# A change to a kernel

A Trainium2 kernel in raw Bass. Each change is traced through the code before it is run; then its result is given, and at the end why.

## The inputs

From the reference program:

~~~python
D_MODEL = 1024
BATCH = 1
SEQ = 256
DEPTH = 2
DEC_BATCH = 8
DEC_SEQ = 1
PAST_LEN = 2048
PAGE_SIZE = 128
MIX_WIDTH = D_MODEL
HG_WIDTH = 3 * D_MODEL // 8
HG_DK = 64
HG_DV = 64
HG_HEADS = HG_WIDTH // HG_DV
RET_WIDTH = 3 * D_MODEL // 8
RET_DV = 64
RET_HEADS = RET_WIDTH // RET_DV
RET_DK = RET_DV // 2
RET_QK = RET_HEADS * RET_DK
S5_WIDTH = MIX_WIDTH - HG_WIDTH - RET_WIDTH
S5_GROUP = 16
S5_GROUPS = S5_WIDTH // S5_GROUP
S5_STATE = 64
D_FF = 4 * D_MODEL
IN_WIDTH = 4 * HG_WIDTH + 2 * RET_QK + 2 * RET_WIDTH + S5_WIDTH
CHUNK = 16
ROPE_BASE = 10000.0
EPS = 1e-5
ALPHA = (2.0 * DEPTH) ** 0.25
BETA = (8.0 * DEPTH) ** -0.25
kernel_name = "hymba_hgrn2_retnet_s5_deepnorm_step"
~~~

The reference program's inputs, by name, type and shape:

~~~text
x_prompt: float32 [1, 256, 1024]
x_sample: float32 [8, 1, 1024]
state_hgrn: float32 [2, 8, 6, 64, 64]
state_ret: float32 [2, 8, 6, 32, 64]
state_s5_re: float32 [2, 8, 16, 64]
state_s5_im: float32 [2, 8, 16, 64]
w_in: float32 [2, 1024, 2944]
hgrn_lb_logits: float32 [2, 384]
hgrn_norm_w: float32 [2, 64]
ret_norm_w: float32 [2, 384]
s5_log_dt: float32 [2, 16]
s5_a_re: float32 [2, 16, 64]
s5_a_im: float32 [2, 16, 64]
s5_b_re: float32 [2, 16, 64, 16]
s5_b_im: float32 [2, 16, 64, 16]
s5_c_re: float32 [2, 16, 16, 64]
s5_c_im: float32 [2, 16, 16, 64]
s5_d: float32 [2, 256]
s5_glu_w: float32 [2, 256, 256]
s5_glu_b: float32 [2, 256]
w_out: float32 [2, 1024, 1024]
ln1_w: float32 [2, 1024]
ln1_b: float32 [2, 1024]
w_up: float32 [2, 1024, 4096]
w_down: float32 [2, 4096, 1024]
ln2_w: float32 [2, 1024]
ln2_b: float32 [2, 1024]
~~~

## The kernel

This version passes the check below. Parts that the changes do not touch are left out, as marked.

~~~python
from contextlib import ExitStack
import numpy as np
import concourse.bass as bass
from concourse import mybir
ALU = mybir.AluOpType
ACT = mybir.ActivationFunctionType
F32 = mybir.dt.float32
F32R = mybir.dt.float32r
U8 = mybir.dt.uint8
DEPTH = 2
D_MODEL = 1024
SEQ = 256
NSAMP = 8
PAST_LEN = 2048
T = SEQ + NSAMP
KT = D_MODEL // 128
# ... lines 17 to 30 left out
SU, HF, HQ, HI, RQ, RK, RV, HGT, RG = 0, 2, 5, 8, 11, 13, 15, 18, 21
# ... lines 32 to 53 left out
PV = {}
# ... lines 55 to 65 left out
    _at += _n
N_CV = _at
MATS = 512 + 512 + 512 + 512
PLAN = [{c: [] for c in range(N_CHUNKS)} for _ in range(DEPTH)]
def _plan(step, *names, layers=range(DEPTH)):
    for layer in layers:
        PLAN[layer][step] += names
S5_FROM = (11, 2)
LATER = (2, 0)
FIRST_LEVEL = (9, 8)
TABLES_AT = DOWN_B
TABLE_PIECES = [UP_A + 4, UP_A + 8] + [DOWN_A + _c for _c in (2, 4, 5, 6, 8, 9, 10, 12, 13, 14)] + [UP_B + _c for _c in range(1, 15)]
WIDE = T + 2
PIECES = (2, 3, 3, 2, 2, 2, 2, 2, 2)
TABLE_STEPS = len(PIECES)
FIRST_UNITS = 10
ROT_AT = 4
_plan(10, *[("s5_tab_in", 0, _t) for _t in range(4)], layers=(0,))
_plan(11, *[("s5_tab_near", 0, _h) for _h in range(2)], layers=(0,))
for _l in range(DEPTH):
    _plan(S5_FROM[_l], ("s5_sel",), layers=(_l,))
    _plan(S5_FROM[_l] + 1, ("s5_in", 0), layers=(_l,))
    _plan(S5_FROM[_l] + 2, ("s5_in", 1), layers=(_l,))
    _plan((14, 5)[_l], ("s5_in_sample",), layers=(_l,))
for _l in range(DEPTH):
    _s = LATER[_l]
    _plan(FIRST_LEVEL[_l] - 1, ("hg_first", 0), ("hg_first", 1), layers=(_l,))
    _plan(FIRST_LEVEL[_l], ("hg_first", 2), layers=(_l,))
    for _r in range(1, 7):
        _plan(8 + _s + _r, *[("hg_level", _r, _h) for _h in range(2)], layers=(_l,))
    _plan(11, ("tr_hi", 0), ("tr_hi", 1), ("tr_hi_sample",), ("tr_hk_sample",), layers=(_l,))
    _plan((14, 5)[_l], ("s5_out", 0), layers=(_l,))
    _plan((15, 6)[_l], ("s5_out", 1), layers=(_l,))
    _plan((15, 7)[_l], ("s5_out_sample",), layers=(_l,))
    for _f in range(3):
        _plan(13 + _s + _f, ("hg_kv", _f), layers=(_l,))
    _plan((18, 10)[_l], ("glu", 0), ("glu", 1), layers=(_l,))
    _plan(15 + _s, ("hg_far", 0), ("hg_far", 1), layers=(_l,))
    _plan(16, ("tr_rk", 0), ("tr_rk", 1), ("ret_score", 0), ("ret_score", 1), layers=(_l,))
    _plan(16 + _s, ("tr_hkd", 0), ("tr_hkd", 1), layers=(_l,))
    _plan(17, ("ret_score", 2), ("ret_score", 3), layers=(_l,))
    _plan(18, ("tr_rv_sample",), ("tr_rk_sample",), ("tr_rv", 0), ("tr_rv", 1), ("ret_score", 4), ("ret_score", 5), layers=(_l,))
    _plan(17 + _s, ("hg_o_sample",), ("hg_o", 0), ("hg_o", 1), ("hg_o", 2), ("hg_state",), layers=(_l,))
    _plan(19 + _s, ("hg_ms",), layers=(_l,))
    if _l:
        _plan(21, ("hg_rs", 0), ("hg_rs", 1), ("hg_rs", 2), layers=(_l,))
_plan(20, ("ret_kv", 0), ("ret_kv", 1), ("ret_o", 0), ("ret_o", 1), ("ret_o", 2), ("ret_state",))
_plan(21, ("ret_o_sample",))
_plan(22, ("ret_mu", 0), ("ret_mu", 1), ("ret_mu", 2))
_plan(22, ("hg_rs", 0), ("hg_rs", 1), ("hg_rs", 2), layers=(0,))
_plan(OUT0, ("ret_var",), ("ret_rs", 0), ("ret_rs", 1), ("ret_rs", 2))
_plan(DOWN_B + 5, ("ln2_shift", 0), ("ln2_shift", 1))
SUMMED = KT - 2
_plan(DOWN_B + 13, ("ln2_mu", "sum"))
_plan(N_CHUNKS - 1, ("ln2_mu", KT - 2), ("ln2_sq", "sum"), ("ln2_sq", KT - 2), ("ln2_mu", KT - 1), ("ln2_sq", KT - 1))
_plan(OUT0 + 2, ("ln1_shift", 0))
_plan(OUT0 + 3, ("ln1_shift", 1))
_plan(OUT0 + 6, ("ln1_sq", 0), ("ln1_sq", 1), ("ln1_mu", 2), ("ln1_sq", 2))
_plan(OUT0 + 7, ("ln1_mu", 3), ("ln1_sq", 3))
BEHIND_SEVEN = 4
_plan(UP_A, *[(_n, _k) for _k in range(4, KT) for _n in ("ln1_mu", "ln1_sq")])
for _l in range(DEPTH - 1):
    _plan(TABLES_AT, *[("s5_tab_in", _l + 1, _t) for _t in range(4)], layers=(_l,))
    _plan(TABLES_AT + 1, *[("s5_tab_near", _l + 1, _h) for _h in range(2)], layers=(_l,))
UNITS_OF = {"s5_out": lambda u: [],
            **{_n + "_shift": lambda u: [u[:1]] if u[1] == 0 else [] for _n in ("ln1", "ln2")},
            "ln1_mu": lambda u: [u[:1]] if u[1] == 2 else [],
            "ln1_sq": lambda u: [u[:1]] if u[1] == 0 else [],
            **{"ln2_" + _n: lambda u: [u[:1]] if u[1] == "sum" else [] for _n in ("mu", "sq")},
            "hg_first": lambda u: [("hg_level", 0, h) for h in range(2)] if u[1] == 0 else []}
UNIT_ORDER = [(_l, u) for _l in range(DEPTH) for c in range(N_CHUNKS) for u in PLAN[_l][c] for u in UNITS_OF.get(u[0], lambda u: [u])(u)]
UNIT_AT = {u: n for n, u in enumerate(UNIT_ORDER)}
BY_ROW_TILE = ("hg_level", "hg_far", "ret_score")
UNITS_DONE = {}
for _at in UNIT_ORDER:
    if _at[1][0] not in BY_ROW_TILE:
        UNITS_DONE[_at] = len(UNITS_DONE) + 1
MIX_BANKS = 4
UNSPLIT = ((0, 1, 2, 3, 4, 5, 6, 7, 8, 9, 10, 11, 12, 13, 14, 15, 16, 17, 18, 19, 20, 21, 23, 24, 25), (12, 13, 14, 15, 16, 17, 18, 19, 20, 21, 22, 23, 24, 25))
SPLIT = [_n % N_CHUNKS not in UNSPLIT[_n // N_CHUNKS] for _n in range(DEPTH * N_CHUNKS)]
FIRST_SPLIT = [min(_c for _c in range(N_CHUNKS) if _c not in UNSPLIT[_l]) for _l in range(DEPTH)]
BY_POOL = 3
BLOCK = 32
PACKED_LEVELS = 5
def build(nc, xT, weights, vectors, matrices, constants, level_masks, state_hg, state_rt, state_s5,
          y_out, hg_p_out, rt_p_out, s5_p_out, hg_s_out, rt_s_out, s5_s_out):
    with ExitStack() as ctx:
        def sb(name, shape, dt=F32):
            return ctx.enter_context(nc.sbuf_tensor(name, shape, dt))
        def sem(name):
            return ctx.enter_context(nc.semaphore(name))
        w_raw = sb("w_raw", [128, RAW_SLOTS, CHUNK])
        w_high = sb("w_high", [128, SPLIT_SLOTS, CHUNK], F32R)
        w_low = sb("w_low", [128, SPLIT_SLOTS, CHUNK], F32R)
        a_high = sb("a_high", [128, KT, T], F32R)
        a_low = sb("a_low", [128, KT, T], F32R)
        X1 = sb("X1", [128, KT, T])
        MIX = sb("MIX", [128, KT, T])
        rot = sb("rot", [128, 2, S5_TILES, S5_CHUNKS])
        mag_step = sb("mag_step", [128, S5_TILES, S5_CHUNKS])
        s5_near = sb("s5_near", [128, S5_TILES, 128])
        consts = sb("consts", [128, N_CV])
        masks = sb("masks", [128, PACKED_LEVELS, BLOCK], U8)
        vecs = sb("vecs", [128, DEPTH, N_PV])
        mats = sb("mats", [128, MATS])
        s5x0 = sb("s5x0", [128, DEPTH, 2, S5_TILES, NSAMP])
        Cs = sb("Cs", [128, S5_TILES, 32])
        s5xs = sb("s5xs", [128, 2, S5_TILES, NSAMP])
        s5fin = sb("s5fin", [128, 2, S5_TILES])
        par = sb("par", [128, 20, S5_TILES])
        low = sb("low", [128, 8, HG_FT])
        st_p = sb("st_p", [128, 5, DV])
        S_hg = sb("S_hg", [128, HG_FT, NSAMP, DV])
        S_rt = sb("S_rt", [128, 2, NSAMP, DV])
        near = sb("near", [128, 2, HG_FT, 2, 128])
        near_packed = sb("near_packed", [128, 2, 2 * HG_FT, BLOCK])
        V_tok = sb("V_tok", [128, 2, 2, 384])
        head_sd = sb("head_sd", [128, 2, 3, HEADS])
        with ExitStack() as residual_stream:
            X = residual_stream.enter_context(nc.sbuf_tensor("X", [128, KT, T], F32))
            with ExitStack() as mixers:
                def msb(name, shape, dt=F32):
                    return mixers.enter_context(nc.sbuf_tensor(name, shape, dt))
                scratch = msb("scratch", [128, 8448])
                Kg = msb("Kg", [128, HG_FT, T])
                Qg = msb("Qg", [128, HG_FT, T])
                Fg = msb("Fg", [128, HG_FT, SEQ])
                Fs = msb("Fs", [128, HG_FT, NSAMP])
                U = msb("U", [128, 2, T])
                QR = msb("QR", [128, 2, T])
                KR = msb("KR", [128, 2, T])
                late = msb("late", [128, 5760])
        with ExitStack() as mlp:
            def fsb(name, shape, dt=F32):
                return mlp.enter_context(nc.sbuf_tensor(name, shape, dt))
            pre_x = fsb("pre_x", [128, KT * T], F32R)
            h_high = fsb("h_high", [128, FF_HALF, T], F32R)
            h_low = fsb("h_low", [128, FF_HALF, T], F32R)
            relu = fsb("relu", [128, 2, T])
            h_full = fsb("h_full", [128, 2, T])
            pre_a = fsb("pre_a", [128, KT + 2, WIDE], F32R)
            row_sums = fsb("row_sums", [128, 2, 2])
        def flat(a, b):
            return scratch[:, a:b]
        tab_in = late[:, 0:2048].rearrange("p (j r n) -> p j r n", j=S5_TILES, r=2)
        tab_out = late[:, 2048:4608].rearrange("p (r j d c) -> p r j d c", r=2, j=S5_TILES, d=S5_STEP + 1)
        gates = late[:, 0:1584].rearrange("p (a b) -> p a b", a=6)
        v_own = [x.rearrange("p (a b) -> p a b", a=NSAMP) for x in (late[0:NSAMP, 1584:2608], late[0:NSAMP, 2608:3632], scratch[0:NSAMP, 3584:4608])]
        V_OWN = (0, 1, 0, 1, 0, 2)
        vs_tok = late[0:NSAMP, 4608:5376].rearrange("p (a b) -> p a b", a=2)
        ks_tok = late[0:NSAMP, 5376:5760]
        kr_tok = late[0:NSAMP, 3632:3888]
        P1, P2, P3 = flat(0, 512), flat(512, 1024), flat(1024, 1536)
        U_step = flat(1536, 2048).rearrange("p (q s k) -> p q s k", q=4, s=2)
        s5_end = flat(2048, 3072).rearrange("p (r j k) -> p r j k", r=2, j=S5_TILES)
        s5tmp = flat(0, 256).rearrange("p (i r j t) -> p i r j t", i=2, r=2, j=S5_TILES)
        U_wide = flat(8192, 8256).rearrange("p (h q t) -> p h q t", h=2, q=4)
        kt_hg = flat(0, 768).rearrange("p (a b) -> p a b", a=2)
        far = flat(768, 1536).rearrange("p (a b c) -> p a b c", a=2, b=3)
        kt_rt = flat(3072, 3584).rearrange("p (a b) -> p a b", a=2)
        qs_rt = flat(2048, 3072).rearrange("p (a b v) -> p a b v", a=2, b=NSAMP)
        qdec = [flat(3072 + 1536 * i, 3840 + 1536 * i).rearrange("p (a b) -> p a b", a=3) for i in range(2)]
        kdec = [flat(3840 + 1536 * i, 4608 + 1536 * i).rearrange("p (a b) -> p a b", a=3) for i in range(2)]
# ... lines 229 to 236 left out
        sq0 = flat(KT * T, KT * T + T)
        sq_r = flat(KT * T + T, KT * T + 2 * T)
        ln1_shift, ln1_d, ln1_rs = (late[:, 4874 + T * i:4874 + T * i + T] for i in range(3))
# ... lines 240 to 321 left out
        xc2_ready = sem("xc2_ready")
# ... lines 323 to 325 left out
        mean2_ready = sem("mean2_ready")
        mean2_copied = sem("mean2_copied")
# ... lines 328 to 337 left out
        dve_step = sem("dve_step")
# ... lines 339 to 409 left out
        def _(sp):
# ... lines 411 to 417 left out
            for m in range(0, KT, 2):
                sp.wait_ge(y_ready, m + 2)
                sp.dma_start(y_out[:, m:m + 2, :], X[:, m:m + 2, :]).then_inc(outs["y"], 16)
            sp.wait_ge(outs["y"], 16 * KT // 2)
        @block.gpsimd
        def _(pool):
# ... lines 424 to 453 left out
            for l in range(DEPTH):
# ... lines 455 to 481 left out
                def centre():
                    pool.wait_ge(mean2_copied, l + 1)
                    for m in range(BY_POOL, KT):
                        pool.wait_ge(xc2_ready, 8 * l + m + 1)
                        pool.tensor_tensor(X[:, m, :], X[:, m, :], ln1_d, ALU.subtract).then_inc(pool_centred, 1)
# ... lines 487 to 499 left out
        def _(pe):
# ... lines 501 to 806 left out
            def ln2_shift(l, u):
                partial_mean(l, u, raw2_ready, 3 * l + u[1] + 1, X, 0, 1)
# ... lines 809 to 819 left out
            def ln2_mu(l, u):
                summed_mean(l, u, xsum2_ready, relu[:, 0, :], xc2_ready, X)
            def ln2_sq(l, u):
                summed_mean(l, u, sqsum2_ready, relu[:, 1, :], xsq2_ready, X1)
            units = dict(s5_tab_in=s5_tab_in, s5_tab_near=s5_tab_near, s5_sel=s5_sel, s5_in=s5_in, s5_in_sample=s5_in_sample, s5_out=s5_out, s5_out_sample=s5_out_sample, tr_hi=tr_hi, tr_hi_sample=tr_hi_sample,
# ... lines 825 to 827 left out
                         ret_var=ret_var, hg_rs=hg_rs, ret_rs=ret_rs, ln1_shift=ln1_shift_, ln1_mu=ln1_mu, ln1_sq=ln1_sq, ln2_shift=ln2_shift, ln2_mu=ln2_mu, ln2_sq=ln2_sq)
            def dense(l, c, kks):
# ... lines 830 to 841 left out
                if not SPLIT[n]:
                    for kk in kks:
# ... lines 844 to 855 left out
                        x = MIX if c >= OUT0 else X
# ... lines 857 to 910 left out
        def _(act):
            def tile(l, c):
                return dense_tile(act, l, c)
            def got(l, name):
                wait_unit(act, l, name)
                return bank(l, name), unit_freed(l, name)
            def copied(s, n, freed):
                act.wait_ge(s, n)
                act.sem_inc(freed, 1)
# ... lines 920 to 934 left out
            def table_copies(l, lx, part):
                if part == 0:
                    for t in range(4):
                        b, fu = got(l, ("s5_tab_in", lx, t))
                        act.activation(tab_in[:, 2 * t:2 * t + 2, :, :], b[:, :].rearrange("p (j r n) -> p j r n", j=2, r=2), ACT.Copy).then_inc(tab_ready, 1)
                        copied(tab_ready, 12 * lx + t + 1, fu)
                else:
                    for h in range(2):
                        b, fu = got(l, ("s5_tab_near", lx, h))
# ... lines 944 to 947 left out
                        copied(tab_ready, 12 * lx + 4 * h + 8, fu)
            def near_top(l, r):
                n = 32 if r == 5 else 64
                for h in range(2):
                    b, fu = got(l, ("hg_level", r, h))
# ... lines 953 to 955 left out
                    copied(near_top_ready, 10 * l + (2 * h + 2 if r == 5 else 9 + h), fu)
# ... lines 957 to 962 left out
            def gate_sigmoid(l, i):
                p, _ = tile(l, HGT + i)
                act.activation(gates[:, i, :], p, ACT.Sigmoid).then_inc(gsig_ready, 1)
            def mixer_work(l, c):
                if HF < c <= HF + 3:
# ... lines 968 to 972 left out
                    copied(sig_ready, 6 * l + 2 * i + 2, fr)
# ... lines 974 to 981 left out
                elif SU < c <= SU + 2:
# ... lines 983 to 985 left out
                    copied(u_ready, 2 * l + i + 1, fr)
                elif HI < c <= HI + 3:
# ... lines 988 to 990 left out
                    copied(v_ready, 6 * l + i + 1, fr)
                elif RQ < c <= RQ + 4:
# ... lines 993 to 996 left out
                    copied(rqk_ready, 4 * l + i + 1, fr)
                elif RV < c <= RV + 3:
# ... lines 999 to 1001 left out
                    copied(v_ready, 6 * l + 3 + i + 1, fr)
# ... lines 1003 to 1023 left out
                if c == S5_FROM[l] + 1:
                    b, fu = got(l, ("s5_sel",))
                    act.activation(U_step, b[:, :].rearrange("p (q s k) -> p q s k", q=4, s=2), ACT.Copy).then_inc(ustep_ready, 1)
                    copied(ustep_ready, l + 1, fu)
                if c == 12:
                    act.wait_ge(table_ready, l + 1)
                    for t in range(2):
                        b, fu = got(l, ("tr_hi", t))
                        act.activation(V_tok[:, t, 0, :], b[:, 0:384], ACT.Copy).then_inc(vtok_ready, 1)
                        copied(vtok_ready, 4 * l + t + 1, fu)
                    b, fu = got(l, ("tr_hi_sample",))
                    act.activation(vs_tok[:, 0, :], b[0:NSAMP, 0:384], ACT.Copy).then_inc(vs_ready, 1)
                    copied(vs_ready, 2 * l + 1, fu)
                    b, fu = got(l, ("tr_hk_sample",))
                    act.activation(ks_tok, b[0:NSAMP, 0:384], ACT.Copy).then_inc(ks_ready, 1)
                    copied(ks_ready, 2 * l + 1, fu)
# ... lines 1040 to 1042 left out
                if c == (19, 11)[l]:
                    for m in range(2):
                        b, fu = got(l, ("glu", m))
                        act.activation(gel[:, m, :], b[:, 0:T], ACT.Sigmoid, bias=pv(l, "glu_b")[:, m:m + 1]).then_inc(gel_ready, 1)
                        copied(gel_ready, 3 * l + m + 2, fu)
                if c == 16 + s:
                    for h in range(2):
                        b, fu = got(l, ("hg_far", h))
                        act.activation(far[:, h, :, :], b[:, 0:384].rearrange("p (a b) -> p a b", a=3), ACT.Copy).then_inc(far_ready, 1)
                        copied(far_ready, 2 * l + h + 1, fu)
                if c == 17 + s:
                    for t in range(2):
                        b, fu = got(l, ("tr_hkd", t))
                        act.activation(kt_hg[:, t, :], b[:, 0:384], ACT.Copy).then_inc(kt_ready, 1)
                        copied(kt_ready, 2 * l + t + 1, fu)
                if c == 18 + s:
                    b, fu = got(l, ("hg_o_sample",))
# ... lines 1060 to 1064 left out
                    copied(ohg_copied, 7 * l + 4, fu)
                    for ft in range(3):
                        b, fu = got(l, ("hg_o", ft))
                        act.activation(MIX[:, ft, 0:SEQ], b[:, 0:SEQ], ACT.Copy).then_inc(ohg_copied, 1)
                        copied(ohg_copied, 7 * l + 4 + ft + 1, fu)
                        act.activation(head_sq[:, ft, :], MIX[:, ft, :], ACT.Square).then_inc(hsq_ready, 1)
                    b, fu = got(l, ("hg_state",))
# ... lines 1072 to 1075 left out
                    copied(stp_ready, 3 * l + 1, fu)
                if c == 19:
                    b, fu = got(l, ("tr_rv_sample",))
                    act.activation(vs_tok[:, 1, :], b[0:NSAMP, 0:384], ACT.Copy).then_inc(vs_ready, 1)
                    copied(vs_ready, 2 * l + 2, fu)
                    b, fu = got(l, ("tr_rk_sample",))
                    act.activation(kr_tok, b[0:NSAMP, 0:256], ACT.Copy).then_inc(ks_ready, 1)
                    copied(ks_ready, 2 * l + 2, fu)
                    for t in range(2):
                        b, fu = got(l, ("tr_rv", t))
                        act.activation(V_tok[:, t, 1, :], b[:, 0:384], ACT.Copy).then_inc(vtok_ready, 1)
                        copied(vtok_ready, 4 * l + 2 + t + 1, fu)
                if c == 20 + s:
                    head_root(l, ("hg_ms",), 0, hsd_ready)
                if c == 21:
                    for ft in range(3):
                        b, fu = got(l, ("ret_o", ft))
                        act.activation(MIX[:, 3 + ft, 0:SEQ], b[:, 0:SEQ], ACT.Copy).then_inc(ort_copied, 1)
                        copied(ort_copied, 11 * l + ft + 1, fu)
                    b, fu = got(l, ("ret_state",))
                    act.activation(st_p[:, 3, :], b[:, 0:64], ACT.Copy).then_inc(stp_ready, 1)
                    act.activation(st_p[0:64, 4, :], b[0:64, 64:128], ACT.Copy).then_inc(stp_ready, 1)
                    copied(stp_ready, 3 * l + 3, fu)
                if c == 22:
                    b, fu = got(l, ("ret_o_sample",))
                    pq = b[:, 0:32].rearrange("p (i b h) -> p i b h", i=2, b=4)
                    for hp in range(2):
                        for bb in range(2):
                            dst = MIX[64 * hp:64 * hp + 64, 3:6, SEQ:T].rearrange("p f (b c) -> p f b c", c=2)[:, :, :, bb]
                            src = pq[64 * bb:64 * bb + 64, :, :, :]
                            act.activation(dst[:, 0:2, :], src[:, 0, :, hp::2].rearrange("p b h -> p h b"), ACT.Copy).then_inc(ort_copied, 1)
                            act.activation(dst[:, 2, :], src[:, 1, :, hp], ACT.Copy).then_inc(ort_copied, 1)
                    copied(ort_copied, 11 * l + 11, fu)
                if c == 23:
                    for ft in range(3):
                        act.wait_ge(orc_ready, 3 * l + ft + 1)
                        act.activation(head_sq[:, 3 + ft, :], MIX[:, 3 + ft, :], ACT.Square).then_inc(rsq_ready, 1)
            def head_root(l, name, w, ready):
                b, fu = got(l, name)
                act.activation(head_sd[:, w, 0:2, :], b[:, 0:12].rearrange("p (t h) -> p t h", t=2), ACT.Sqrt, scale=1.0 / 64, bias=cv("eps")).then_inc(ready, 1)
                act.activation(head_sd[0:NSAMP, w, 2, :], b[0:NSAMP, 12:18], ACT.Sqrt, scale=1.0 / 64, bias=cv("eps")[0:NSAMP]).then_inc(ready, 1)
                copied(ready, 2 * l + 2, fu)
            def split_a(l, m, ready, n):
                act.wait_ge(ready, n)
                act.activation(a_high[:, m, :], MIX[:, m, :], ACT.Copy).then_inc(ahigh_ready, 1)
            def mixer_end(l):
                act.wait_ge(chunk_done, l * N_CHUNKS + N_IN)
                for i in (0, 1, 2):
                    split_a(l, i, hmix_ready, 3 * l + i + 1)
                for i in (6, 7):
                    split_a(l, i, glu_done, l + 1)
                gate_sigmoid(l, 5)
                head_root(l, ("ret_var",), 1, rsd_ready)
                for i in range(3, 6):
                    split_a(l, i, rmix_ready, 3 * l + i - 2)
            def ln1_columns(l):
                at, _ = PV["ln1_w"]
                act.activation(pre_a[:, 0:KT, T:WIDE].rearrange("p k j -> p j k"), vecs[:, l, at:at + 2 * KT].rearrange("p (j k) -> p j k", j=2), ACT.Copy).then_inc(columns_ready, 1)
            def ln1_scaled(l, m):
                act.wait_ge(xc_ready, 8 * l + m + 1)
                act.activation(pre_high[m][:, 0:T], X1[:, m, :], ACT.Copy, scale=pv(l, "ln1_w")[:, m:m + 1]).then_inc(prehigh_ready, 1)
            def ln1_square(l, m):
                act.activation(sq[:, m, :], X1[:, m, :], ACT.Square).then_inc(xsq_ready, 1)
            def ln1_mean(l):
                b, fu = got(l, ("ln1_mu",))
                act.activation(ln1_d, b[:, 0:T], ACT.Copy).then_inc(mean_ready, 1)
                act.activation(sq0, b[:, 0:T], ACT.Square).then_inc(mean_ready, 1)
                copied(mean_ready, 2 * l + 2, fu)
            def ln1_deviation(l):
                act.wait_ge(var_ready, l + 1)
                act.activation(sq0, sq_r, ACT.Sqrt, bias=cv("eps")).then_inc(deviation_ready, 1)
            def ln1_step(l, c):
                if c == OUT0 + 4:
                    b, fu = got(l, ("ln1_shift",))
                    act.activation(ln1_shift, b[:, 0:T], ACT.Copy, scale=float(KT / 2)).then_inc(shift_ready, 1)
                    copied(shift_ready, l + 1, fu)
                    ln1_columns(l)
                for at, tiles in ((OUT0 + 5, (0, 1, 2)), (OUT0 + 6, (3, 4)), (OUT0 + 7, (5, 6)), (OUT0 + 7, (7,))):
                    if c == at:
                        for m in tiles:
                            ln1_scaled(l, m)
                        for m in tiles:
                            ln1_square(l, m)
                if c == UP_A:
                    ln1_mean(l)
            def ln1_output(l, m):
                act.wait_ge(xn_ready, 8 * l + m + 1)
                act.activation(X1[:, m, :], X1[:, m, :], ACT.Identity, bias=pv(l, "ln1_b")[:, m:m + 1]).then_inc(x1_ready, 1)
                act.wait_ge(x1_ready, 8 * l + m + 1)
                act.activation(a_high[:, m, :], X1[:, m, :], ACT.Copy).then_inc(ahigh_ready, 1)
            def ln2_square(l, m):
                act.wait_ge(xc2_ready, 8 * l + m + 1)
                act.activation(X1[:, m, :], X[:, m, :], ACT.Square).then_inc(xsq2_ready, 1)
            def ln2_step(l, c):
                k = c - DOWN_B
                if k == 6:
                    b, fu = got(l, ("ln2_shift",))
                    act.activation(ln1_shift, b[:, 0:T], ACT.Copy, scale=float(KT / 2)).then_inc(shift2_ready, 1)
                    copied(shift2_ready, l + 1, fu)
                if k == 8:
                    for m in range(3):
                        ln2_square(l, m)
                elif k > 8 and k % 2:
# ... lines 1179 to 1188 stand in the diff
                    act.wait_ge(scaled2_ready, 8 * l + m + 1)
                    to, done = (a_high, ahigh_ready) if l + 1 < DEPTH else (X, y_ready)
                    act.activation(to[:, m, :], X[:, m, :], ACT.Identity, bias=pv(l, "ln2_b")[:, m:m + 1]).then_inc(done, 1)
            def ln2_output(l, m):
                act.wait_ge(a_ready, 24 * (l + 1) + m + 1)
                act.activation(X[:, m, :], X[:, m, :], ACT.Identity, bias=pv(l, "ln2_b")[:, m:m + 1]).then_inc(x2_ready, 1)
            def linear_sums(l, m):
                act.wait_ge(chunk_done, l * N_CHUNKS + UP_A + m + 1)
                g = l * N_TILES + tile_index(UP_A + m)
                act.activation(row_sums[:, m % 2, :], stream_bank[g % STREAM_BANKS][:, T:WIDE], ACT.Copy).then_inc(sums_ready, 1)
            def linear_hidden(l, m):
                n = 16 * l + m
                act.wait_ge(linear_ready, n + 1)
                act.activation(relu[:, m % 2, :], relu[:, m % 2, :], ACT.Relu, scale=-1.0, bias=row_sums[:, m % 2, 1:2]).then_inc(linear_relu, 1)
                if m >= 2:
                    act.wait_ge(h_ready, 32 * l + m - 1)
                act.wait_ge(linear_relu, n + 1)
                act.activation(h_full[:, m % 2, :], relu[:, m % 2, :], ACT.Square).then_inc(linear_full, 1)
                act.wait_ge(linear_full, n + 1)
                act.activation(h_high[:, m, :], h_full[:, m % 2, :], ACT.Copy).then_inc(hhigh_ready, 1)
            def hidden(l, m):
                c = UP_B + m - FF_HALF
                p, fr = tile(l, c)
                n = FF_HALF * l + m - FF_HALF
                if m >= FF_HALF + 2 or l:
                    act.wait_ge(hfull_ready, n - 1)
                act.activation(relu[:, m % 2, :], p, ACT.Relu).then_inc(relu_ready, 1)
                copied(relu_ready, n + 1, fr)
                act.wait_ge(hfull_ready, n + 1)
                act.activation(h_high[:, m % FF_HALF, :], h_full[:, m % 2, :], ACT.Copy).then_inc(hhigh_ready, 1)
            for m in range(0, KT, 2):
                act.dma_start(X[:, m:m + 2, :], xT[:, m:m + 2, :]).then_inc(x_loaded[m // 2], 16)
            act.wait_ge(vecs_loaded, 16)
            s5_dt(0)
            act.wait_ge(dve_step, 3)
            act.activation(low[:, 0:2, :], low[:, 2:4, :], ACT.Exp).then_inc(softmax_exp, 1)
            s5_sin(0)
            split_high(0)
            for m in range(KT):
                if m % 2 == 0:
                    act.wait_ge(x_loaded[m // 2], 16)
                act.activation(a_high[:, m, :], X[:, m, :], ACT.Copy).then_inc(ahigh_ready, 1)
            split_high(1)
            for l in range(DEPTH):
                for c in range(N_CHUNKS):
                    n = l * N_CHUNKS + c
                    if split_late(n + 1):
                        split_high(n + 1)
                    if not split_late(n + AHEAD):
                        split_high(n + AHEAD)
                    if c < N_IN:
                        mixer_work(l, c)
                        if l and c in (1, 2, 3, 4):
                            ln2_output(l - 1, 2 * c - 2)
                            ln2_output(l - 1, 2 * c - 1)
                        if l == 0 and c == ROT_AT:
                            s5_rot(0)
                        if c == N_IN - 1:
                            mixer_end(l)
                    elif c <= UP_A:
                        ln1_step(l, c)
                    elif c <= DOWN_A:
                        m = c - 1 - UP_A
                        linear_sums(l, m)
                        if m == 0:
                            ln1_deviation(l)
                        else:
                            linear_hidden(l, m - 1)
                        if c == DOWN_A:
                            linear_hidden(l, m)
                        if c == UP_A + 3 and l + 1 < DEPTH:
                            act.wait_ge(table_ready, l + 1)
                            s5_dt(l + 1)
                        if c == UP_A + 12 and l + 1 < DEPTH:
                            s5_sin(l + 1)
                    elif c < UP_B:
                        if c == DOWN_A + 1:
                            ln1_output(l, 0)
# ... lines 1267 to 1278 left out
        def _(dve):
            last = {"sem": None, "n": 0}
            count = {}
            def put(ins, s=None):
                s = dve_step if s is None else s
                count[s.name] = count.get(s.name, 0) + 1
                ins.then_inc(s, 1)
                last["sem"], last["n"] = s, count[s.name]
            def settle():
                dve.wait_ge(last["sem"], last["n"])
            def chain(ins, s=None):
                put(ins, s)
                settle()
            def free(s):
                settle()
                dve.sem_inc(s, 1)
            def got(l, name):
                wait_unit(dve, l, name)
                return bank(l, name), unit_freed(l, name)
# ... lines 1298 to 1303 left out
            def split_low(n):
# ... lines 1305 to 1307 left out
                put(tt(w_low[:, n % SPLIT_SLOTS, :], w_raw[:, n % RAW_SLOTS, :], w_high[:, n % SPLIT_SLOTS, :].bitcast(F32), ALU.subtract), low_ready)
            def split_a(l, part, k, src, m):
                dve.wait_ge(ahigh_ready, 24 * l + 8 * part + k + 1)
                put(tt(a_low[:, m, :], src[:, m, :], a_high[:, m, :].bitcast(F32), ALU.subtract), a_ready)
            def s5_tables(l):
# ... lines 1313 to 1353 left out
                chain(tt(row(T0), row(T0), row(T1), ALU.subtract))
# ... lines 1355 to 1362 left out
                settle()
# ... lines 1364 to 1381 left out
                settle()
# ... lines 1383 to 1397 left out
                put(tt(tab_out[:, 0, :, 0, :], t0[:, 0, :, :], t1[:, 1, :, :], ALU.subtract))
                put(stt(tab_out[:, 1, :, 0, :], t0[:, 1, :, :], -1.0, t1[:, 0, :, :], ALU.mult, ALU.subtract))
                chain(ts(Cs[:, :, :], C_s5[:, :, 1, :], -1.0, None, ALU.mult))
                yield
                for d in range(S5_STEP):
# ... lines 1403 to 1407 left out
                    chain(tt(dst[:, 1, :, :], t0[:, 1, :, :], t1[:, 0, :, :], ALU.subtract), pow_ready if d == S5_STEP - 1 else None)
# ... lines 1409 to 1411 left out
                for i in range(S5_STEP - 1, 0, -1):
# ... lines 1413 to 1416 left out
                    put(tt(dst[:, 0, :, :], t0[:, 0, :, :], t1[:, 1, :, :], ALU.subtract))
                    chain(tt(dst[:, 1, :, :], t0[:, 1, :, :], t1[:, 0, :, :], ALU.add), pow_ready if i == 1 else None)
                    if i == 1:
                        dve.sem_inc(table_ready, 1)
                    yield
            def run(pieces):
                for _ in pieces:
                    pass
            def s5_half(l, h):
                b, fu = got(l, ("s5_in", h))
# ... lines 1427 to 1432 left out
                settle()
# ... lines 1434 to 1437 left out
                chain(tt(P1[:, 256:512], P1[:, 256:512], P2[:, 0:256], ALU.subtract))
# ... lines 1439 to 1441 left out
                settle()
                put(tt(p1, p2, c, ALU.mult))
                chain(tt(p3, p2, s, ALU.mult))
                put(tt(s5_end[:, 0, js, :], p1[:, 0, :, :], p3[:, 1, :, :], ALU.subtract))
# ... lines 1446 to 1455 left out
            def s5_states(l):
                settle()
# ... lines 1458 to 1463 left out
                put(tt(s5fin[:, 0, :], s5fin[:, 0, :], row(T0), ALU.subtract))
# ... lines 1465 to 1467 left out
                b, fu = got(l, ("s5_in_sample",))
# ... lines 1469 to 1474 left out
                put(tt(s5xs[:, 0, :, :], by_re[:, 0, :, :], by_im[:, 1, :, :], ALU.subtract))
# ... lines 1476 to 1478 left out
                put(tt(by_re[:, 0, :, :], by_re[:, 0, :, :], by_im[:, 1, :, :], ALU.subtract))
                chain(tt(by_re[:, 1, :, :], by_re[:, 1, :, :], by_im[:, 0, :, :], ALU.add))
                chain(tt(s5xs[:, :, :, :], s5xs[:, :, :, :], by_re, ALU.add), s5fin_ready)
                dve.sem_inc(fu, 1)
                dve.sem_inc(xss_ready, 1)
            def s5_gelu_argument(l):
# ... lines 1485 to 1490 left out
                b, fu = got(l, ("s5_out_sample",))
# ... lines 1492 to 1499 left out
            def level_decay(l, r):
# ... lines 1501 to 1510 left out
                settle()
# ... lines 1512 to 1522 left out
                settle()
# ... lines 1524 to 1526 left out
            def near_level(l, r):
# ... lines 1528 to 1530 left out
                for h in range(2):
                    b, fu = got(l, ("hg_level", r, h))
                    put(dve.copy_predicated(near_packed[:, h, :, :], m, b[:, 0:2 * HG_FT * BLOCK].rearrange("p (a c) -> p a c", a=2 * HG_FT)), near_ready)
                free(got(l, ("hg_level", r, 0))[1])
                dve.sem_inc(fu, 1)
            def rotary(l, X_):
                sw = swapped
                settle()
# ... lines 1539 to 1552 left out
            def hgrn_sample_add(l, ft):
                b, fu = got(l, ("hg_kv", ft))
                S = S_hg[:, ft, :, :].rearrange("p b v -> p (b v)")
                settle()
                put(tt(S, S, b[:, :], ALU.add), shg_ready)
                free(fu)
            def hgrn_sample_q(l):
                settle()
# ... lines 1561 to 1563 left out
            def ret_sample_add(l, i):
                b, fu = got(l, ("ret_kv", i))
# ... lines 1566 to 1569 left out
            def ret_sample_q(l):
                settle()
# ... lines 1572 to 1574 left out
            def ret_scores(l, h):
                b, fu = got(l, ("ret_score", h))
# ... lines 1577 to 1579 left out
            def ret_k_decay(l, t):
                b, fu = got(l, ("tr_rk", t))
# ... lines 1582 to 1587 left out
            def head_scale(l, name, w, ready):
                settle()
                for ft in range(3):
                    b, fu = got(l, (name, ft))
                    put(tt(MIX[:, 3 * w + ft, :], MIX[:, 3 * w + ft, :], b[:, 0:T], ALU.mult), ready)
                    free(fu)
            def mixer_work(l, c):
# ... lines 1595 to 1621 left out
                if c == 15 + s:
                    for h in range(2):
                        wait_unit(dve, l, ("hg_level", 6, h))
                    settle()
# ... lines 1626 to 1653 left out
                if c == 23:
                    for ft in range(3):
                        b, fu = got(l, ("ret_mu", ft))
                        put(tt(MIX[:, 3 + ft, :], MIX[:, 3 + ft, :], b[:, 0:T], ALU.subtract), orc_ready)
                        free(fu)
                if c == (23, 22)[l]:
                    settle()
                    put(tt(MIX[:, 0:3, :], MIX[:, 0:3, :], gates[:, 0:3, :], ALU.mult))
                    head_scale(l, "hg_rs", 0, hmix_ready)
            def mixer_end(l):
# ... lines 1664 to 1667 left out
                settle()
# ... lines 1669 to 1673 left out
            def residual(l, m):
# ... lines 1675 to 1677 left out
                if m < 4:
                    put(stt(X1[:, m, :], X[:, m, :], ALPHA, p, ALU.mult, ALU.add), xraw_ready)
                else:
                    settle()
                    put(tt(X1[:, m, :], X[:, m, :], p, ALU.add), xc_ready)
                free(fr)
            def shift(l, m):
                put(tt(X1[:, m, :], X1[:, m, :], ln1_shift, ALU.subtract), xc_ready)
            def shifted_input(l, m):
                put(stt(X[:, m, :], X[:, m, :], ALPHA, ln1_shift, ALU.mult, ALU.subtract))
            def columns_low(l, ks):
                at, _ = PV["ln1_w"]
                wb = vecs[:, l, at:at + 2 * KT].rearrange("p (j k) -> p k j", j=2)
                for k in ks:
                    put(tt(pre_low[k][:, T:WIDE], wb[:, k, :], pre_high[k][:, T:WIDE].bitcast(F32), ALU.subtract))
            def scaled_low(l, m):
                dve.wait_ge(prehigh_ready, 8 * l + m + 1)
                put(stt(pre_low[m][:, 0:T], X1[:, m, :], pv(l, "ln1_w")[:, m:m + 1], pre_high[m][:, 0:T].bitcast(F32), ALU.mult, ALU.subtract), pre_ready)
            def ln1_step(l, c):
                if OUT0 < c < UP_A:
                    residual(l, c - 1 - OUT0)
                if c == OUT0 + 4:
                    dve.wait_ge(shift_ready, l + 1)
                    settle()
# ... lines 1702 to 1705 left out
                    columns_low(l, (0, 1))
                if c == OUT0 + 5:
                    shifted_input(l, 5)
                    for m in (0, 1):
                        scaled_low(l, m)
                if c == OUT0 + 6:
                    shifted_input(l, 6)
                    shifted_input(l, 7)
                    columns_low(l, range(2, KT - 1))
                    for m in (2, 3):
                        scaled_low(l, m)
                if c == OUT0 + 7:
                    columns_low(l, (KT - 1,))
                    for m in (4, 5):
                        scaled_low(l, m)
                    residual(l, 7)
                    for m in (6, 7):
                        scaled_low(l, m)
                if c == UP_A:
                    b, fu = got(l, ("ln1_sq",))
                    dve.wait_ge(mean_ready, 2 * l + 2)
                    put(tt(sq_r, b[:, 0:T], sq0, ALU.subtract), var_ready)
                    free(fu)
            def linear(l, m):
                dve.wait_ge(sums_ready, 16 * l + m + 1)
                p, fr = tile(l, UP_A + m)
                put(stt(relu[:, m % 2, :], ln1_d, row_sums[:, m % 2, 0:1], p, ALU.mult, ALU.subtract))
                free(fr)
                if m == 0:
                    dve.wait_ge(deviation_ready, l + 1)
                    chain(dve.reciprocal(ln1_rs, sq0))
                put(tt(relu[:, m % 2, :], relu[:, m % 2, :], ln1_rs, ALU.mult), linear_ready)
            def ln1_scale(l, m):
                chain(tt(X1[:, m, :], X1[:, m, :], ln1_d, ALU.subtract))
                put(stt(X1[:, m, :], X1[:, m, :], pv(l, "ln1_w")[:, m:m + 1], ln1_rs, ALU.mult, ALU.mult), xn_ready)
            def residual_down(l, m):
                p, fr = tile(l, DOWN_B + 2 * m + 1)
                put(tt(X[:, m, :], X[:, m, :], p, ALU.add), raw2_ready if m < 3 else xc2_ready)
                free(fr)
            def ln2_shifted(l, m, s=None):
                put(tt(X[:, m, :], X[:, m, :], ln1_shift, ALU.subtract), s)
            def ln2_step(l, c):
                k = c - DOWN_B
                if k % 2 == 0:
                    residual_down(l, k // 2 - 1)
                if k == 7:
                    dve.wait_ge(shift2_ready, l + 1)
                    for m in range(3):
                        ln2_shifted(l, m, xc2_ready)
                    ln2_shifted(l, 3)
                    settle()
                if k == 9:
                    for m in range(4, KT):
                        ln2_shifted(l, m)
                    settle()
                if k == 8:
                    settle()
                    chain(tt(relu[:, 0, :], X[:, 2, :], X[:, 3, :], ALU.add))
                if k in (10, 12):
                    settle()
                    put(tt(relu[:, 0, :], relu[:, 0, :], X[:, k // 2 - 1, :], ALU.add), xsum2_ready if k // 2 == SUMMED else None)
                if k == 9:
                    dve.wait_ge(xsq2_ready, 8 * l + 2)
                    chain(tt(relu[:, 1, :], X1[:, 0, :], X1[:, 1, :], ALU.add))
                if k in (10, 11, 13, 15):
                    m = 2 if k == 10 else (k - 5) // 2
                    dve.wait_ge(xsq2_ready, 8 * l + m + 1)
                    chain(tt(relu[:, 1, :], relu[:, 1, :], X1[:, m, :], ALU.add), sqsum2_ready if m + 1 == SUMMED else None)
            def half_down(l, m):
                p, fr = tile(l, DOWN_A + 2 * m + 1)
                dve.wait_ge(x1_ready, 8 * l + m + 1)
                put(stt(X[:, m, :], X1[:, m, :], ALPHA, p, ALU.mult, ALU.add))
                free(fr)
            def hidden(l, m):
                n = FF_HALF * l + m - FF_HALF
                dve.wait_ge(relu_ready, n + 1)
                put(tt(h_full[:, m % 2, :], relu[:, m % 2, :], relu[:, m % 2, :], ALU.mult), hfull_ready)
            def hidden_low(l, m):
# ... lines 1784 to 1799 stand in the diff
                    if m >= BY_POOL:
# ... lines 1801 to 1806 stand in the diff
                        scaled(m + 2)
                    if l + 1 < DEPTH:
                        dve.wait_ge(ahigh_ready, 24 * (l + 1) + m + 1)
                        put(stt(a_low[:, m, :], X[:, m, :], pv(l, "ln2_b")[:, m:m + 1], a_high[:, m, :].bitcast(F32), ALU.add, ALU.subtract), a_ready)
            dve.wait_ge(vecs_loaded, 16)
            lg = [pv(l, "logits") for l in range(DEPTH)]
            chain(tt(low[:, 4, :], lg[0], lg[1], ALU.max))
            chain(tt(low[:, 2, :], lg[0], low[:, 4, :], ALU.subtract))
            chain(tt(low[:, 3, :], lg[1], low[:, 4, :], ALU.subtract))
            first_table = s5_tables(0)
            def pieces(n):
                for _ in range(n):
                    next(first_table, None)
            pieces(2)
            split_low(0)
            for m in range(KT):
                split_a(0, 0, m, X, m)
            split_low(1)
            dve.wait_ge(softmax_exp, 1)
            chain(tt(low[:, 4, :], low[:, 0, :], low[:, 1, :], ALU.add))
            chain(dve.reciprocal(low[:, 4, :], low[:, 4, :]))
            chain(tt(low[:, 2, :], low[:, 0, :], low[:, 4, :], ALU.mult))
            chain(tt(low[:, 3, :], low[:, 1, :], low[:, 4, :], ALU.mult))
            chain(tt(low[:, 0, :], low[:, 2, :], low[:, 2, :], ALU.subtract))
            chain(tt(low[:, 3, :], low[:, 2, :], low[:, 3, :], ALU.add))
            chain(tt(low[:, 1, :], low[:, 3, :], low[:, 2, :], ALU.subtract))
            for l in range(DEPTH):
                chain(ts(low[:, 6 + l, :], low[:, l, :], -1.0, 1.0, ALU.mult, ALU.add), bounds_ready if l == DEPTH - 1 else None)
            for l in range(DEPTH):
                for c in range(N_CHUNKS):
                    n = l * N_CHUNKS + c
                    if split_late(n + 1):
                        split_low(n + 1)
                    if not split_late(n + AHEAD):
                        split_low(n + AHEAD)
                    if l == 0 and c < TABLE_STEPS:
                        pieces(PIECES[c])
                    if l == 0 and c == TABLE_STEPS:
                        run(first_table)
                        dve.wait_ge(const_loaded, 48)
                    if c < N_IN:
                        mixer_work(l, c)
                        if c == N_IN - 1:
                            mixer_end(l)
                    elif c <= UP_A:
                        ln1_step(l, c)
                        if c == UP_A:
                            table = s5_tables(l + 1) if l + 1 < DEPTH else iter(())
                    elif c <= DOWN_A:
                        m = c - 1 - UP_A
                        linear(l, m)
                        if m:
                            hidden_low(l, m - 1)
                        if c == DOWN_A:
                            hidden_low(l, m)
                            ln1_scale(l, 0)
                    elif c < UP_B:
                        m = (c - DOWN_A) // 2
                        if (c - DOWN_A) % 2:
                            if m + 1 < KT:
                                ln1_scale(l, m + 1)
                            split_a(l, 2, m, X1, m)
                        else:
                            half_down(l, m - 1)
                    elif c <= DOWN_B:
                        if c == UP_B:
                            half_down(l, KT - 1)
                        else:
                            hidden(l, c - 1 - UP_B + FF_HALF)
                            hidden_low(l, c - 1 - UP_B + FF_HALF)
                    else:
                        ln2_step(l, c)
                    if c in TABLE_PIECES:
                        next(table, None)
                    if c == TABLES_AT:
                        run(table)
                    if c == N_CHUNKS - 1:
                        residual_down(l, KT - 1)
# ... lines 1885 to 1904 left out
    def put(name, value):
        a, n = CV[name]
        c[:, a:a + n] = value
# ... lines 1908 to 1949 left out
    def put(name, value):
        at, n = PV[name]
        vec[:, :, at:at + n] = value
# ... lines 1953 to 2003 left out
~~~

## The check

Each version is built for the chip and then run in the instruction-level simulator with its race detector on. The run must end, and the outputs must be finite and agree with the reference within bounds. A version can fail by a data race, a semaphore race, a deadlock, NaN or inf, wrong values, a read of memory that it has not written, or a refusal by the build. The simulator fills memory that was never written with NaN and refuses most reads of bytes that still belong to an earlier tile.

## Change 1, to the kernel above

~~~diff
--- before.py
+++ after.py
@@ -1179,10 +1179,9 @@
                     ln2_square(l, (k - 3) // 2)
             def norm(l):
                 ln2_square(l, KT - 1)
-                b, fu = got(l, ("ln2_mu",))
+                b, _ = got(l, ("ln2_mu",))
+                act.activation(sq0, b[:, 0:T], ACT.Square).then_inc(mean2_ready, 1)
                 act.activation(ln1_d, b[:, 0:T], ACT.Copy).then_inc(mean2_copied, 1)
-                copied(mean2_copied, l + 1, fu)
-                act.activation(sq0, ln1_d, ACT.Square).then_inc(mean2_ready, 1)
                 act.wait_ge(var2_ready, l + 1)
                 act.activation(sq0, sq_r, ACT.Sqrt, bias=cv("eps")).then_inc(deviation2_ready, 1)
                 for m in range(KT):
@@ -1784,16 +1783,18 @@
                 dve.wait_ge(hhigh_ready, 32 * l + m + 1)
                 put(tt(h_low[:, m % FF_HALF, :], h_full[:, m % 2, :], h_high[:, m % FF_HALF, :].bitcast(F32), ALU.subtract), h_ready)
             def norm(l):
-                def centred(m):
-                    put(tt(X[:, m, :], X[:, m, :], ln1_d, ALU.subtract))
-                dve.wait_ge(mean2_copied, l + 1)
-                centred(0)
+                def centred(m, mean=ln1_d):
+                    put(tt(X[:, m, :], X[:, m, :], mean, ALU.subtract))
+                mu, fm = got(l, ("ln2_mu",))
+                settle()
+                centred(0, mu[:, 0:T])
                 ms, fs = got(l, ("ln2_sq",))
                 dve.wait_ge(mean2_ready, l + 1)
                 put(tt(sq_r, ms[:, 0:T], sq0, ALU.subtract), var2_ready)
                 free(fs)
-                for m in range(1, BY_POOL):
-                    centred(m)
+                dve.wait_ge(mean2_copied, l + 1)
+                dve.sem_inc(fm, 1)
+                centred(1)
                 dve.wait_ge(deviation2_ready, l + 1)
                 chain(dve.reciprocal(sq_r, sq0))
                 def scaled(m):
@@ -1801,6 +1802,7 @@
                         dve.wait_ge(pool_centred, (KT - BY_POOL) * l + m - BY_POOL + 1)
                     put(stt(X[:, m, :], X[:, m, :], pv(l, "ln2_w")[:, m:m + 1], sq_r, ALU.mult, ALU.mult), scaled2_ready)
                 scaled(0)
+                centred(2)
                 scaled(1)
                 for m in range(KT):
                     if m + 2 < KT:
~~~

### Trace

1. The hunks in diff order.
   - ACT `norm`, reads: `Square` now takes its input from the `ln2_mu` PSUM bank instead of `ln1_d` and runs before the `Copy`. Touched: that bank, `sq0`, `ln1_d`, `mean2_ready`, `mean2_copied`.
   - ACT `norm`, release: `copied(mean2_copied, l + 1, fu)` goes, so ACT no longer waits on its copy or frees the bank.
   - DVE `norm`, start: `got(l, ("ln2_mu",))` and `settle()` are added, and `centred(0, mu[:, 0:T])` reads the PSUM bank. The wait on `mean2_copied` moves below `free(fs)`, followed by `dve.sem_inc(fm, 1)`.
   - DVE `norm`, middle: the loop over m = 1, 2 becomes `centred(1)` alone.
   - DVE `norm`, end: `centred(2)` now stands between `scaled(0)` and `scaled(1)`.

2. ACT's order. `act.activation(sq0, b[:, 0:T], ACT.Square)` and `act.activation(ln1_d, b[:, 0:T], ACT.Copy)` both read PSUM, which ScalarE may do, and write separate fp32 SBUF ranges. Neither reads the other's output, so the removed wait inside `copied` is not needed between them. The later Sqrt overwrites `sq0`. It waits on `var2_ready`, which DVE raises from the subtraction that reads `sq0` after waiting on `mean2_ready`. That chain closes both hazards on `sq0`.

3. Who may free the mean bank? Its readers are ACT Square, ACT Copy and DVE `centred(0)`. Before `sem_inc(fm, 1)`, DVE waits on `mean2_ready` for the Square and on `mean2_copied` for the Copy. Its own `centred(0)` precedes the `sq_r` subtraction, and `free(fs)` settles on that later DVE instruction. There is one increment per layer, as before. `wait_unit` and `unit_freed` are in left-out lines. The printed code already frees unit banks from DVE in `free(fu)`, by the same handle. The release closes.

4. Can the new waits deadlock? PE computes `ln2_mu` and `ln2_sq` at chunk N_CHUNKS - 1. ACT needs only the mean unit for its two activations, then `var2_ready`. DVE needs the mean unit, the square unit and `mean2_ready`, and issues the variance before waiting on `mean2_copied`. ACT issues that Copy before its wait on `var2_ready`. If PE waited for the freed mean bank before computing `ln2_sq`, a cycle could arise. But the two `"sum"` entries stand next to each other in UNIT_ORDER and MIX_BANKS is 4; the bank function itself is left out. No cycle shows.

5. Is `centred(0, mu[:, 0:T])` legal? It is a VectorE `tensor_tensor` with one SBUF input, `X[:, 0, :]`, and one PSUM input of width T = 264. The PSUM rule forbids two PSUM inputs, not one. Both are fp32 on 128 partitions. Legality closes.

6. Are the readers of the mean bank ordered against each other? After the PE unit completes, ACT issues Square and Copy on that bank, and DVE issues `centred(0)` on the same bank behind only `wait_unit` and its own `settle()`. The DVE wait on `mean2_ready` comes after `centred(0)` and the one on `mean2_copied` is later still. ACT waits for nothing at or after DVE's `centred(0)` before its reads.
   Both engines cover partitions 0 to 127 and columns 0 to 263 of one bank with no order between them. The Trainium skill's PSUM page states that ScalarE and VectorE accesses overlapping in one bank and quadrant raise a collision, reads against reads included. In the old code DVE took the mean from `ln1_d` after `mean2_copied`, so one engine alone read the bank. Whether the simulator reports read against read is not stated, but a PSUM bank conflict is named in the check.
   The printed code orders a comparable pair. ACT copies `row_sums` out of a stream bank, and DVE waits on `sums_ready` before reading that bank in `linear`. This step leaves an unordered pair.

7. Does `X[:, 0, :]` have earlier accesses still open at `centred(0)`? Its last DVE write is `ln2_shifted` at k = 7, followed by `settle()`. ACT's square of tile 0 was waited for at k = 9 by `xsq2_ready >= 8 * l + 2`. The DVE sum over tiles 0 and 1 reads X1, not X. In the printed unit list PE's late mean work takes the `relu` sum plus tiles 6 and 7, and the unit wait covers it. This place closes.

8. The tail for layer 0, instruction by instruction. `centred(1)` increments dve_step, then `dve.wait_ge(deviation2_ready, 1)`, then `chain(dve.reciprocal(sq_r, sq0))`, which waits for a dve_step count that includes `centred(1)`. So `scaled(0)` and `scaled(1)` find tiles 0 and 1 settled. Next come `scaled(0)` with scaled2_ready, `centred(2)` with dve_step, `scaled(1)` with scaled2_ready. The loop at m = 0 then takes `m + 2 < KT` and issues `scaled(2)` at once.

9. What orders `scaled(2)` after `centred(2)`? `centred(2)` writes `X[:, 2, :]`; `scaled(2)` reads and rewrites the same 264 columns. `scaled` waits only if `m >= BY_POOL`, and BY_POOL is 3, so m = 2 takes no wait. `put` does not wait; only `chain`, `settle` and `free` do. The first DVE wait after `centred(2)` is on `ahigh_ready` in layer 0, after `scaled(2)` is issued. In layer 1 there is no such wait, and the next is `scaled(3)`'s on `pool_centred`, also later. Nothing waits on the dve_step increment of `centred(2)`.

10. Does the issue order suffice? The Trainium skill's VectorE page warns that a same-engine read-after-write is not made safe by the drain and needs a semaphore. It also reports that one intervening DVE op removed the stale read on silicon, and `scaled(1)` does intervene. That is a measured timing effect, not a semaphore order for a race detector to see. The kernel settles such dependences explicitly: `ln1_scale` uses `chain` on X1 before its second instruction on the same tile, `linear` passes through `free(fr)` between its two writes of `relu`, and the old loop put `centred(2)` before the reciprocal's `chain`. The moved line loses exactly that settlement.

11. Other moved accesses. Pool's `centre` still waits on `mean2_copied` before reading `ln1_d`. `centred(1)` follows DVE's own wait on `mean2_copied`, so its read of `ln1_d` is covered, and `centred(2)` follows it on the same queue. Pool centres m = 3 to 7 and DVE 0 to 2, so no tile is missed or done twice. The arithmetic order per tile is intact and the values would be right in program order.

12. Forecast. Strongest is the missing wait between `centred(2)` and `scaled(2)` on `X[:, 2, :]`, present on every schedule in both layers. Met earlier in time, but dependent on overlap and on how reads are judged, is the ACT and DVE reading of one mean bank. Both belong to the data-race class. No deadlock or illegal operand was found. The remaining doubt is whether the detector accepts in-order execution on one engine and read-against-read on a bank.

Verdict before the run: it fails with a data race (chance of passing: 12 in 100).

### Result

The version failed with a data race.

~~~text
PsumBankConflict: PSUM bank conflict (core 0): DVE READ(mix3) and the earlier Activation READ(mix3) both use PSUM bank 6, partitions 0-31, and nothing orders them: the earlier instruction is Activation instruction #363 and engine DVE is only synchronized with Activation instructions through #360.
Prior Instruction I-8032 : ACT Activation out=[dt.float32@late_set+5138:[[5760, 128], [1, 264]]] in=[dt.float32@mix3_set:[[512, 128], [1, 264]], 0, 1, 0] func=ActivationFunctionType.Copy  update:S[mean2_copied]++1
Current Instruction I-10285 : DVE TensorTensor wait:S[xc2_ready]>=8 out=[dt.float32@X_set:[[2112, 128], [1, 264]]] in=[dt.float32@X_set:[[2112, 128], [1, 264]], dt.float32@mix3_set:[[512, 128], [1, 264]]] op=AluOpType.subtract  update:S[dve_step]++1
~~~

## Trying a fix

Step 6 found this fault: bank 6 is the `ln2_mu` bank, mix3. Activation #363 is the `Copy` into `ln1_d`, while DVE, synchronized only through #360, issues `centred(0, mu[:, 0:T])`. Both ACT waits must precede it. Step 9's unsettled `centred(2)` needs mending too.

~~~diff
--- before.py
+++ after.py
@@ -1788,10 +1788,10 @@
                 mu, fm = got(l, ("ln2_mu",))
                 settle()
+                dve.wait_ge(mean2_ready, l + 1)
+                dve.wait_ge(mean2_copied, l + 1)
                 centred(0, mu[:, 0:T])
                 ms, fs = got(l, ("ln2_sq",))
-                dve.wait_ge(mean2_ready, l + 1)
                 put(tt(sq_r, ms[:, 0:T], sq0, ALU.subtract), var2_ready)
                 free(fs)
-                dve.wait_ge(mean2_copied, l + 1)
                 dve.sem_inc(fm, 1)
                 centred(1)
@@ -1804,4 +1804,5 @@
                 scaled(0)
                 centred(2)
+                settle()
                 scaled(1)
                 for m in range(KT):
~~~

Both ACT reads of the mean bank now complete before DVE's read, and the bank is released only after all three. ACT issues Square and Copy before its wait on `var2_ready`, so the earlier waits form no cycle. The new `settle()` waits for the dve_step increment of `centred(2)` before `scaled(2)` can start. What remains is the left-out handling of units: a release by DVE instead of ACT could disturb an order of increments there. Chance of passing: 86 in 100.

The patched version passed the check.

The run confirms that the reported bank conflict is gone; the patched version was not run on a chip. The patch cures it but gives up the overlap of `centred(0)` and the variance subtraction with ACT's `Copy`. "Both ACT waits must precede it" is too strong: ACT issues `Square` before `Copy` in one FIFO queue, and no run tried `mean2_copied` alone. The added `settle()` was not tested alone either.

## Why change 1 failed

The deciding rule is in the message and on the Trainium skill's PSUM page: two engines must not use one bank and quadrant unordered, reads included. Before the change ACT alone read the mean bank, and `dve.wait_ge(mean2_copied, l + 1)` stood ahead of DVE's read of `ln1_d`. On hardware the collision error, and mostly wrong data, are to be expected whenever the two reads overlap.

The trace in hindsight. Step 6 decided it and found the reported pair; the result settles its doubt whether read against read is reported. Its remark that a PSUM bank conflict is named in the check is false: the check as printed lists data races and other classes but no bank conflict, and the message gives that name. Step 12 misranks: it puts the missing wait between `centred(2)` and `scaled(2)` first and calls the bank pair "dependent on overlap". The bank pair has no ordering wait on any schedule and was the fault reported. The second fault stays unconfirmed: the VectorE page says that the drain does not make a same-engine read-after-write safe, but also that one intervening DVE op removed the stale read, and `scaled(1)` intervenes. The failing run stopped at the bank conflict, and the patched version already has a `settle()` after `centred(2)`, so neither run shows the detector's view of it. Step 4 places all of `ln2_mu` at chunk N_CHUNKS - 1; `_plan(DOWN_B + 13, ("ln2_mu", "sum"))` puts its first part earlier, which changes nothing in the verdict. Steps 3 and 4 rested partly on left-out lines (`wait_unit`, `unit_freed`, bank choice); the pass shows no fault in DVE's release of the mean bank.

To carry over. When a change makes a second engine access a PSUM bank, for example to read it directly instead of an SBUF copy, check that the access is ordered against every access by the first engine to the same quadrants of that bank, reads included; a shared wait on the producer orders neither reader against the other.
